# A change to a kernel

A Trainium2 kernel in raw Bass. Each change is traced through the code before it is run; then its result is given, and at the end why.

## The inputs

From the reference program:

~~~python
D_MODEL = 1024
BATCH = 1
SEQ = 256
DEPTH = 2
DEC_BATCH = 1
DEC_SEQ = 256
PAST_LEN = 128
HEAD_DIM = 64
N_Q_HEADS = 8
N_KV_HEADS = 2
Q_PER_KV = N_Q_HEADS // N_KV_HEADS
ATTN_WIDTH = N_Q_HEADS * HEAD_DIM
KV_WIDTH = N_KV_HEADS * HEAD_DIM
WINDOW = 128
ATTN_BLOCK = 128
KEY_SPAN = ATTN_BLOCK + 2 * WINDOW
ROPE_THETA = 10000.0
SSD_HEADS = 16
SSD_HEAD_DIM = 64
SSD_WIDTH = SSD_HEADS * SSD_HEAD_DIM
SSD_GROUPS = 2
SSD_HEADS_PER_GROUP = SSD_HEADS // SSD_GROUPS
SSD_STATE = 128
SSD_CONV = 5
SSD_CHUNK = 128
XBC_WIDTH = SSD_WIDTH + 2 * SSD_GROUPS * SSD_STATE
MIX_WIDTH = ATTN_WIDTH + SSD_WIDTH
IN_PROJ_WIDTH = ATTN_WIDTH + 2 * KV_WIDTH + SSD_WIDTH + XBC_WIDTH + 2 * SSD_HEADS
D_FF = 2816
FFN_CONV = 3
DEEPNORM_ALPHA = (2 * DEPTH) ** 0.25
DEEPNORM_BETA = (8 * DEPTH) ** -0.25
EPS = 1e-5
MASK_VALUE = -1e30
kernel_name = "hymba_style_bidir_ssd_swa_encoder"
_drawn_inputs = setup_inputs
def setup_inputs(seed: int = 0) -> dict:
    key = jax.random.key(seed)
    ks = jax.random.split(key, 24)
    f32 = jnp.float32
    nrm = lambda k, shape: jax.random.normal(k, shape, dtype=f32)
    dt0 = jnp.exp(jax.random.uniform(ks[9], (DEPTH, 2, SSD_HEADS), dtype=f32,
                                     minval=math.log(1e-3), maxval=math.log(1e-1)))
    return {
        "x_prompt": nrm(ks[0], (BATCH, SEQ, D_MODEL)),
        "x_sample": nrm(ks[1], (DEC_BATCH, DEC_SEQ, D_MODEL)),
        "ln_in_g": 1.0 + 0.02 * nrm(ks[2], (D_MODEL,)),
        "ln_in_b": 0.02 * nrm(ks[3], (D_MODEL,)),
        "w_in": nrm(ks[4], (DEPTH, D_MODEL, IN_PROJ_WIDTH)) * D_MODEL ** -0.5,
        "attn_sink": 0.5 * nrm(ks[5], (DEPTH, N_Q_HEADS)),
        "ssd_conv_w": nrm(ks[6], (DEPTH, SSD_CONV, XBC_WIDTH)) * SSD_CONV ** -0.5,
        "ssd_conv_b": 0.02 * nrm(ks[7], (DEPTH, XBC_WIDTH)),
        "ssd_a_log": jnp.log(jax.random.uniform(ks[8], (DEPTH, 2, SSD_HEADS), dtype=f32, minval=1.0, maxval=16.0)),
        "ssd_dt_bias": dt0 + jnp.log(-jnp.expm1(-dt0)),
        "ssd_d": 1.0 + 0.02 * nrm(ks[10], (DEPTH, SSD_HEADS)),
        "ssd_norm_g": 1.0 + 0.02 * nrm(ks[11], (DEPTH, SSD_WIDTH)),
        "w_out": nrm(ks[12], (DEPTH, MIX_WIDTH, D_MODEL)) * (MIX_WIDTH ** -0.5 * DEEPNORM_BETA),
        "ln1_g": 1.0 + 0.02 * nrm(ks[13], (DEPTH, D_MODEL)),
        "ln1_b": 0.02 * nrm(ks[14], (DEPTH, D_MODEL)),
        "w_up": nrm(ks[15], (DEPTH, D_MODEL, 2 * D_FF)) * D_MODEL ** -0.5,
        "ffn_conv_w": nrm(ks[16], (DEPTH, FFN_CONV, D_FF)) * FFN_CONV ** -0.5,
        "ffn_conv_b": 0.02 * nrm(ks[17], (DEPTH, D_FF)),
        "w_down": nrm(ks[18], (DEPTH, D_FF, D_MODEL)) * (D_FF ** -0.5 * DEEPNORM_BETA),
        "ln2_g": 1.0 + 0.02 * nrm(ks[19], (DEPTH, D_MODEL)),
        "ln2_b": 0.02 * nrm(ks[20], (DEPTH, D_MODEL)),
    }
def setup_inputs(seed=0):
    import zlib
    import numpy as np
    out = dict(_drawn_inputs(seed))
    spreads = {}
    factors = {'attn_sink': 8.0,
     'ssd_conv_b': 4.431,
     'ssd_d': 8.0,
     'ssd_norm_g': 6.741,
     'ffn_conv_b': 8.0}
    for name, (base, spread) in spreads.items():
        noise = np.random.default_rng([zlib.crc32(name.encode()), seed]).standard_normal(out[name].shape)
        drawn = base * np.exp(spread * noise) if base else spread * noise
        out[name] = __import__('jax').numpy.asarray(drawn.astype(out[name].dtype))
    for name, factor in factors.items():
        out[name] = (out[name] * factor).astype(out[name].dtype)
    return out
~~~

## The kernel

This version passes the check below. Parts that the changes do not touch are left out, as marked.

~~~python
from contextlib import ExitStack
import functools
import numpy as np
import concourse.bass as bass
from concourse import mybir
F32 = mybir.dt.float32
F32R = mybir.dt.float32r
ALU = mybir.AluOpType
ACT = mybir.ActivationFunctionType
AX_X = mybir.AxisListType.X
P = 128
DEPTH, D_MODEL, SEQ, NSEQ = 2, 1024, 256, 2
TOK = NSEQ * SEQ
BLK = 128
NBLK = TOK // BLK
HEAD = 64
QPK = 4
SSD_HEADS, SSD_WIDTH, STATE = 16, 1024, 128
HPG = 8
D_FF = 2816
CT = D_MODEL // P
FT = D_FF // P
ALPHA = (2 * DEPTH) ** 0.25
EPS = 1e-5
MASK = -1e30
SCALE = HEAD ** -0.5
U_DT = 0
U_K, U_V, U_Q = 1, 2, 3
U_CONV = 7
N_CONV = 12
U_Z = U_CONV + N_CONV
U_OUT = 27
N_OUT = 12
U_UP = U_OUT + N_OUT
U_DOWN = U_UP + 2 * FT
UNITS = U_DOWN + FT
RING = 5
AHEAD = RING - 1
BY_DMA = range(11, 31)
SILU_POOL = range(1, 4)
SQ = 32
LAST = 3
FINAL = 4
PM = {}
PF = {}
def _columns(table, widths):
    at = 0
    for name, w in widths:
        table[name] = (at, at + w)
        at += w
    return at
PM_W = _columns(PM, [("conv_w", N_CONV * 5), ("conv_b", N_CONV), ("norm_g", CT), ("sink", 8),
                     ("a_log", 32), ("dt_bias", 32), ("d_col", CT)])
PF_W = _columns(PF, [("conv_w", FT * 3), ("conv_b", FT), ("ln1_g", CT), ("ln1_b", CT),
                     ("ln2_g", CT), ("ln2_b", CT)])
CN = {}
CN_W = _columns(CN, [("ident", P), ("eps", 1), ("ln_g", CT), ("ln_b", CT), ("upper", P), ("lower", P), ("after", P),
                     ("before", P), ("cos", SEQ), ("sin", SEQ),
                     ("delta", HPG), ("neg_low", 1), ("is_a", 1), ("is_b", 1), ("a_of", 2), ("b_of", 2), ("cap_fwd", P), ("cap_bwd", P), ("fold", 32)])
PAIRS = [(g, t) for g in range(2) for t in range(NBLK)]
PRODS = [(i, kind) for i in range(len(PAIRS)) for kind in ("fwd", "bwd", "off")]
CN_HEAD = CN["upper"][0]
ATTN = [(t, m) for t in range(NBLK) for m in range(2)]
A0 = 8
AV_AT = {A0 + 6: 0, A0 + 9: 1}
CB_AT = {12: (0, 1), 13: (2,), 15: (3,)}
TOP = float(np.finfo(np.float32).max)
def mixer_schedule():
    steps = []
    for n in range(U_OUT):
        i = n - A0
        if n in AV_AT:
            steps += [("AVP", AV_AT[n])] + [("AV", 4 * AV_AT[n] + a) for a in range(4)]
        steps += [("G", n), ("E", n)]
        if n == 18:
            steps += [("SE", 0)]
        if U_Z <= n < U_OUT - 1:
            steps += [("SW", n - U_Z)]
        if 0 <= i < 8:
            steps += [("AS", i), ("AM", i)]
        if n - 1 - U_CONV in SILU_POOL:
            steps += [("SIL2", n - 1 - U_CONV)]
        if i == 8:
            steps += [("PT", 7), ("SIL2", n - 1 - U_CONV), ("XS", n - 1 - U_CONV)]
        j = n - 2 - U_CONV
        if n in CB_AT:
            steps += [("CB", c) for c in CB_AT[n]]
        if 4 <= j < N_CONV:
            steps += [("T", j)]
        if U_CONV < n < U_Z - 1:
            steps += [("SL", n - 1 + AHEAD)]
        if n == 1:
            steps += [("DTT", 0), ("SX", 0), ("ROT", 4), ("SP", 0)]
        if n == 3:
            steps += [("SP2", 0)]
# ... lines 96 to 171 left out
SCHED = mixer_schedule()
FIRST_BANK = 2
PAIR_BANK = (2, 0, 4, 6)
TP_BANKS = ((2, 3, 0, 1), (4, 5, 6, 7))
NORMS = 2 * DEPTH + 1
def unit_bank(n):
    return FIRST_BANK + n if n < 2 else n % 2
def trunk(nc, x_in, units, pm_d, pf_d, cn_d, gb_d, h_d, y_d):
    ctx = ExitStack()
    with ctx:
        def sb(name, shape, dt=F32):
            return ctx.enter_context(nc.sbuf_tensor(name, shape, dt))
        def sem(name):
            return ctx.enter_context(nc.semaphore(name))
        STEP = 2048
# ... lines 187 to 192 left out
        KB = 1024
        ARENA_KB = 106
# ... lines 195 to 211 left out
        def at(name, kb, shape, dtype=F32, start=None):
            return nc.alloc_sbuf_tensor_at(name, shape, dtype, offset=(base if start is None else start) + int(kb * KB))
# ... lines 214 to 226 left out
        sc = [at("sc0", 34, [P, QPK, SEQ]), at("sc1", 38, [P, QPK, SEQ])]
# ... lines 228 to 257 left out
        ps = ctx.enter_context(nc.psum_tensor("ps", [P, 8, 512], F32))
        def f(view):
            return view.bitcast(F32)
        def cst(name, lo=0, hi=None):
            a, b = CN[name]
            return cn[:, a + lo:(b if hi is None else a + hi)]
        def pmc(name, lo=0, hi=None):
            a, b = PM[name]
            return pm[:, a + lo:(b if hi is None else a + hi)]
# ... lines 267 to 273 left out
        link = sem("dve_link")
# ... lines 275 to 282 left out
        aux_full, t_evac, cb_done = sem("aux_full"), sem("t_evac"), sem("cb_done")
# ... lines 284 to 290 left out
        as_const, as_full, as_max = sem("as_const"), sem("as_full"), sem("as_max")
        as_exp, as_den, as_norm = sem("as_exp"), sem("as_den"), sem("as_norm")
        pt_done, ah_done, al_done = sem("pt_done"), sem("ah_done"), sem("al_done")
        rms_sq, rms_pair, rms_mm, rms_std = sem("rms_sq"), sem("rms_pair"), sem("rms_mm"), sem("rms_std")
# ... lines 295 to 309 left out
        def take(use, free, counted, key, releases, counts=True):
            use[key] = len(free)
            free.append(releases)
            if counts:
                counted[key] = len(counted) + 1
# ... lines 315 to 337 left out
        AUX_N = len(aux_counted)
        def aux_bank(key):
            return 6 + aux_use[key] % 2
        def wait_aux_free(eng, L, key):
            n = aux_use[key] - 2
            if n >= 0:
                for s, per, count in aux_free[n]:
                    eng.wait_ge(s, L * per + count)
        def wait_aux_full(eng, L, key):
            eng.wait_ge(aux_full, L * AUX_N + aux_counted[key])
        def unit(L, n):
            return L * UNITS + n
        def by_dma(m):
            return m < DEPTH * UNITS and m % UNITS in BY_DMA
        def splits(m):
            return sum(not by_dma(n) for n in range(m))
        def adds(m):
            return sum(by_dma(n) for n in range(m))
        def wait_split(eng, m):
            if by_dma(m):
                eng.wait_ge(low_added[m % RING], 16 * sum(by_dma(n) and n % RING == m % RING for n in range(m + 1)))
            else:
                eng.wait_ge(unit_split, splits(m + 1))
        def wait_high(eng, idx, s, j):
            eng.wait_ge(ln_hi, (idx * NSEQ + s) * 4 + j + 1)
        def wait_low(eng, idx, s, j):
            if idx == 0 and s == 0:
                eng.wait_ge(entry_low, j + 1)
            elif idx == 0:
                eng.wait_ge(h_low, j + 1)
            elif j < 2:
                eng.wait_ge(h_low, (idx * NSEQ + s) * 2 + j + 1)
            else:
                eng.wait_ge(h_lows, ((idx - 1) * NSEQ + s) * 2 + j - 1)
        def summed(idx, t):
            return idx * NBLK + max(idx - 1, 0) + t + 1 + (1 if idx and t == NBLK - 1 else 0)
        def transposed(s, c):
            return ps[:, TP_BANKS[s][c // 2], (c % 2) * SEQ:(c % 2 + 1) * SEQ]
        def pair_of(x, s, j):
            return x[:, 2 * j:2 * j + 2, token_cols(s)]
        def dt_raw(m):
            return raw[:, m % RING, 0:CT * 32].rearrange("p (c n) -> p c n", n=32)
        def dt_part(w, m, low):
            return w[:, m % RING, :].rearrange("p (c n) -> p c n", n=P)[:, :, 32 * low:32 * low + 32]
        def token_cols(s):
            return slice(s * SEQ, (s + 1) * SEQ)
        def valued(n):
            return ps[:, 4 + n % 4, 0:2 * QPK * SQ].rearrange("p (j t q) -> p j t q", j=QPK, q=SQ)
        def attended(x, n):
            b, a = divmod(n, 4)
            return x[:, 0:QPK, b * SEQ:(b + 1) * SEQ].rearrange("p j (t q) -> p j t q", t=2)[:, :, :, a * SQ:(a + 1) * SQ]
        def norm_columns(idx):
            if idx == 0:
                return cst("ln_g"), cst("ln_b")
            which = "ln1" if idx % 2 else "ln2"
            (g0, g1), (b0, b1) = PF[which + "_g"], PF[which + "_b"]
            return pf[:, g0:g1], pf[:, b0:b1]
        block = ctx.enter_context(nc.Block())
        @block.sync
        def _(sp_eng):
            def load(m):
                if m >= RING:
                    sp_eng.wait_ge(unit_used, m - RING + 1)
                if m % UNITS == U_DT:
                    sp_eng.dma_start(raw[:, m % RING, 0:CT * 32], units[m][:, 0:CT * 32]).then_inc(raw_loaded[m % RING], 16)
                else:
                    sp_eng.dma_start(raw[:, m % RING, :], units[m]).then_inc(raw_loaded[m % RING], 16)
            def load_gb(idx):
                sp_eng.dma_start(gb[:], gb_d[idx].unsqueeze(0).broadcast_to((P, 2, D_MODEL))).then_inc(gb_loaded, 16)
# ... lines 407 to 452 left out
            def lows(idx):
                for s in range(NSEQ):
                    first = idx == 0 and s == 0
                    for j in () if idx == 0 and s else range(4) if first else (2, 3):
                        pool.wait_ge(ln_hi, (idx * NSEQ + s) * 4 + j + 1)
                        nc.gpsimd.tensor_tensor(pair_of(hlo, s, j), hfm[:, 2 * j:2 * j + 2, :], f(pair_of(hhi, s, j)),
                                                ALU.subtract).then_inc(entry_low if first else h_lows, 1)
# ... lines 460 to 513 left out
        def _(act):
            A = nc.scalar.activation
            def split(m):
                if m < DEPTH * UNITS:
                    act.wait_ge(raw_loaded[m % RING], (m // RING) * 16 + 16)
                    if m % UNITS == U_DT:
                        A(dt_part(whi, m, 0), dt_raw(m), ACT.Copy).then_inc(unit_hi, 1)
                    else:
                        A(whi[:, m % RING, :], raw[:, m % RING, :], ACT.Copy).then_inc(unit_hi, 1)
                    if by_dma(m):
                        act.wait_ge(unit_hi, m + 1)
                        A(wlo[:, m % RING, :], f(whi[:, m % RING, :]), ACT.Copy, scale=-1.0).then_inc(low_minus, 1)
            def squares(idx, t):
                act.wait_ge(ln_mu, (idx - 1) * NBLK + t + 1)
                A(junk[:], hb[:, t, :], ACT.Square, bias=st[:, t, 1:2], accum_out=st[:, t, 2:3]).then_inc(ln_var, 1)
                act.wait_ge(ln_var, (idx - 1) * NBLK + t + 1)
                A(st[:, t, 3:4], st[:, t, 2:3], ACT.Sqrt, scale=1.0 / D_MODEL, bias=cst("eps")).then_inc(ln_std, 1)
            def root_first(t):
                act.wait_ge(ln_sum, t + 1)
                A(st[:, t, 3:4], st[:, t, 2:3], ACT.Sqrt, bias=cst("eps")).then_inc(ln_std, 1)
# ... lines 534 to 546 left out
            def high(idx, s, j):
                if j % 2:
                    act.wait_ge(fm_odd, (idx * NSEQ + s) * 4 + j + 1)
                else:
                    act.wait_ge(fm_even, (idx * NSEQ + s) * 4 + j + 2)
                A(pair_of(hhi, s, j), hfm[:, 2 * j:2 * j + 2, :], ACT.Copy).then_inc(ln_hi, 1)
            def highs(idx, s):
                wide(idx, s, 1)
                high(idx, s, 0)
                high(idx, s, 1)
                high(idx, s, 2)
                wide(idx, s, 3)
                high(idx, s, 3)
# ... lines 560 to 573 left out
            def root_table():
                A(spare[:], cst("eps"), ACT.Sqrt).then_inc(ln_table, 1)
# ... lines 576 to 590 left out
            for L in range(DEPTH):
                act.wait_ge(pm_loaded, L * 16 + 16)
                for what, i in SCHED:
# ... lines 594 to 598 left out
                    elif what == "E" and U_CONV <= i < U_Z:
# ... lines 600 to 603 left out
                        elif j == 0:
                            act.wait_ge(h_spilled, L * 16 + 16)
                        A(cv[:, j % 2, :], ps[:, i % 2, :], ACT.Identity, scale=pmc("conv_w", 5 * j + 2, 5 * j + 3),
                          bias=pmc("conv_b", j, j + 1)).then_inc(conv_center, 1)
                    elif what == "E" and i < U_Z:
# ... lines 609 to 621 left out
                    elif what == "E":
                        c = i - U_Z
                        act.wait_ge(unit_used, L * UNITS + i + 1)
                        if c >= 1:
                            act.wait_ge(zs_done, L * CT + c)
                        A(zt[:], ps[:, i % 2, :], ACT.Tanh, scale=0.5).then_inc(tanh_done, 1)
                    elif what == "SILU":
                        act.wait_ge(conv_taps, L * 4 * N_CONV + 4 * i + 4)
# ... lines 630 to 635 left out
                        if i in SILU_POOL:
                            A(dst, cv[:, i % 2, :], ACT.Tanh, scale=0.5).then_inc(tanh_raw, 1)
                            act.wait_ge(tanh_raw, L * len(SILU_POOL) + i - SILU_POOL[0] + 1)
                            A(dst, dst, ACT.Copy, bias=1.0).then_inc(conv_tanh, 1)
                        else:
                            A(dst, cv[:, i % 2, :], ACT.Tanh, scale=0.5).then_inc(conv_tanh, 1)
                    elif what == "SP":
                        act.wait_ge(dt_abs, L + 1)
                        A(sp[:, 2, :], sp[:, 1, :], ACT.Exp, scale=-1.0).then_inc(dt_exp, 1)
                        A(neg_a[:], pmc("a_log"), ACT.Exp).then_inc(dt_exp, 1)
                    elif what == "SP2":
                        act.wait_ge(dt_floor, L + 1)
# ... lines 648 to 656 left out
                    elif what == "T":
                        wait_aux_full(act, L, ("T", i))
                        A(xs_tm[:, :, (i - 4) * P:(i - 3) * P], ps[:, aux_bank(("T", i)), :].rearrange("p (t c) -> p t c", c=P),
                          ACT.Copy, scale=0.5).then_inc(t_evac, 1)
                    elif what == "CB":
                        wait_aux_full(act, L, (what, i))
                        src = ps[:, aux_bank((what, i)), :].rearrange("p (g b q) -> p g b q", g=2, q=P)
                        for own in (True, False):
                            t = i if own else i ^ 1
                            A(cb[:, 0 if own else 1, 2 * t:2 * t + 2, :], src[:, :, t % 2, :], ACT.Copy,
                              scale=0.25).then_inc(cb_done, 1)
                    elif what == "VT":
                        wait_aux_full(act, L, ("VT", 0))
                        A(v_tm[:], ps[:, aux_bank(("VT", 0)), :].rearrange("p (t c) -> p t c", c=P),
                          ACT.Copy).then_inc(v_done, 1)
                    elif what == "SE":
                        i, kind = PRODS[i]
                        k = 3 * i + ("fwd", "bwd", "off").index(kind)
                        if kind != "off":
                            act.wait_ge(capped, 2 * (L * 8 + i) + (2 if kind == "bwd" else 1))
                            e = e_bwd if kind == "bwd" else e_fwd[i % 2]
                            A(e[:], e[:], ACT.Exp).then_inc(exp_done, 1)
                        else:
                            act.wait_ge(seg_full, L * 8 + i + 1)
                            if i >= 2:
                                wait_aux_full(act, L, ("SD", i - 2))
                            b0 = 2 + 2 * (k % 2)
                            A(e_off[i % 2][:].rearrange("p h q -> p (h q)"),
                              ps[:, b0:b0 + 2, :].rearrange("p b n -> p (b n)"), ACT.Exp).then_inc(exp_done, 1)
                    elif what == "AX":
                        act.wait_ge(as_max, L * 8 + i + 1)
                        if i >= 2:
                            act.wait_ge(pt_done, L * 8 + i - 1)
                        for j in range(QPK):
                            A(sc[i % 2][:, j, :], ps[:, 2 + j // 2, (j % 2) * SEQ:(j % 2 + 1) * SEQ], ACT.Exp, scale=SCALE,
                              bias=ast[:, i % 2, 1, j:j + 1], accum_out=ast[:, i % 2, 3, j:j + 1])
                        A(ast[:, i % 2, 4, :], ast[:, i % 2, 2, :], ACT.Exp).then_inc(as_exp, 1)
                    elif what == "AV":
                        wait_aux_full(act, L, ("AVP", i // 4))
                        A(attended(ahi, i), valued(i), ACT.Copy).then_inc(ah_done, 1)
                    elif what == "SQ":
                        act.wait_ge(gated, L * 8 + (4 if i < 4 else 8))
                        if i >= 4:
                            act.wait_ge(rms_pair, L * 7 + (1 if i < 6 else 2))
                        A(sqr[i % 4][:], zs[:, i, :], ACT.Square).then_inc(rms_sq, 1)
                    elif what == "RS":
                        act.wait_ge(rms_pair, L * 7 + 7)
                        A(rms_hi[:], rms_sum[0][:], ACT.Copy).then_inc(rms_high, 1)
                    elif what == "RMS":
                        act.wait_ge(rms_mm, L + 1)
# ... lines 707 to 712 left out
                def glu(k):
# ... lines 714 to 716 left out
                    v0, _ = PF["conv_b"]
                    A(gcv[:], ps[:, bank, :], ACT.Identity, scale=pf[:, k * 3 + w0 + 1:k * 3 + w0 + 2],
                      bias=pf[:, k + v0:k + v0 + 1]).then_inc(glu_center, 1)
                    split(unit(L, n + AHEAD))
# ... lines 721 to 739 left out
        def _(pe):
            mm = nc.tensor.matmul
            def three(out, slot, cols, xhi, xlo, start, stop):
                mm(out, whi[:, slot, cols], xhi, start=start, stop=False)
                mm(out, whi[:, slot, cols], xlo, start=False, stop=False)
                return mm(out, wlo[:, slot, cols], xhi, start=False, stop=stop)
            def by_columns(slot, bank, between=None):
                for c in range(CT):
                    if between and c == CT // 2:
                        between()
                    last = three(ps[:, bank, :], slot, slice(c * P, (c + 1) * P), hhi[:, c, :], hlo[:, c, :],
                                 c == 0, c == CT - 1)
                last.then_inc(unit_used, 1)
            def values(L, b):
                pe.wait_ge(v_spread, (L + 1) * 256)
                pe.wait_ge(pt_done, L * 8 + 4 * b + 4)
                wait_aux_free(pe, L, ("AVP", b, "first"))
                wait_aux_free(pe, L, ("AVP", b))
                if b:
                    pe.wait_ge(al_done, L * 8 + 4)
                blocks = SEQ // SQ
                for kb in range(blocks):
                    for a in range(P // SQ):
                        rows = slice(a * SQ, (a + 1) * SQ)
                        for g in range(2):
                            last = mm(ps[g * HEAD:(g + 1) * HEAD, 4 + a, 0:2 * QPK * SQ],
                                      v_rep[rows, b * blocks + kb, g * HEAD:(g + 1) * HEAD],
                                      p_t[rows, :, kb, 2 * g:2 * g + 2, :, :],
                                      start=kb == 0, stop=kb == blocks - 1, skip_group_check=True)
                last.then_inc(aux_full, 1)
            def keep_warm(n, bank):
                for _ in range(n):
                    mm(ps[:, bank, 0:P], avg[:], avg[:], start=True, stop=True)
            def part(idx, used, n, s, kind, tiles):
                slot, bank = (used + n) % RING, (FIRST_BANK, FIRST_BANK + 1, 0)[n]
                for c in tiles:
                    x = (hlo if kind == "hi lo" else hhi)[:, c, token_cols(s)]
                    w = (wlo if kind == "lo hi" else whi)[:, slot, c * P:(c + 1) * P]
                    out = ps[:, bank, token_cols(s)]
                    if n == 0 and idx % 2 == 0:
                        out, w = ps[0:64, bank, token_cols(s)], whi[:, slot, c * P:c * P + 64]
                    stop = c == CT - 1 and kind == ("hi lo" if n == 0 and idx % 2 == 0 else "lo hi")
                    last = mm(out, w, x, start=c == 0 and kind == "hi hi", stop=stop, skip_group_check=True)
                    if s and stop:
                        last.then_inc(unit_used, 1)
# ... lines 785 to 869 left out
            def transposes(idx, t):
                s = t // 2
                pe.wait_ge(ln_normed, idx * NBLK + t + 1)
                pe.wait_ge(ln_sum, summed(idx, 2 * s + 1))
                for c in range(CT):
                    last = nc.tensor.transpose(transposed(s, c)[:, (t % 2) * BLK:(t % 2 + 1) * BLK],
                                               hb[:, t, c * P:(c + 1) * P], ident)
                last.then_inc(tp_full, 1)
            def three_rows(bank, slot, xhi, xlo, start, stop):
                t, half = divmod(bank, 2)
                rows, cols = slice(t * BLK, (t + 1) * BLK), slice(half * 512, (half + 1) * 512)
                mm(ps[:, bank, :], xhi[:, rows], whi[:, slot, cols], start=start, stop=False)
                mm(ps[:, bank, :], xlo[:, rows], whi[:, slot, cols], start=False, stop=False)
                return mm(ps[:, bank, :], xhi[:, rows], wlo[:, slot, cols], start=False, stop=stop)
            def by_rows(slot, xhi, xlo, start=False, before=None, banks=range(8), ends=True):
                for b in banks:
                    if before and b in before:
                        pe.wait_ge(*before[b])
                    last = three_rows(b, slot, xhi, xlo, start, False)
                if ends:
                    last.then_inc(unit_used, 1)
# ... lines 891 to 908 left out
            def final_units(units4, used):
                for t in range(NBLK):
                    for half in range(2):
                        for j, (slot, xhi, xlo) in enumerate(units4):
                            if t == 0 and half == 0:
                                wait_split(pe, used + j)
                            last = three_rows(2 * t + half, slot, xhi, xlo, False, j == FINAL - 1)
                        if half or t == NBLK - 1:
                            last.then_inc(acc_done, 1)
# ... lines 918 to 932 left out
            for L in range(DEPTH):
                for what, i in SCHED:
# ... lines 935 to 987 left out
                    elif what == "AA":
# ... lines 989 to 992 left out
                        for t in range(NBLK):
                            for d, w in enumerate(("upper", "lower")):
# ... lines 995 to 997 left out
                                logs = ln_dt[:, 2 * (2 * t + d):2 * (2 * t + d) + 2, :, :, :].rearrange("p m r s h -> p (m r s h)")
                                mm(out, sides, cst(w), start=True, stop=False, skip_group_check=True)
                                last = mm(out, logs, ident, start=False, stop=True, skip_group_check=True)
                        last.then_inc(aux_full, 1)
                    elif what == "AO":
                        wait_aux_free(pe, L, (what, i))
                        for t in range(NBLK):
# ... lines 1005 to 1008 left out
                            logs = ln_dt[:, 2 * (2 * t + d):2 * (2 * t + d) + 2, :, :, :].rearrange("p m r s h -> p (m r s h)")
                            mm(out, sides, cst("after" if d == 0 else "before"), start=True, stop=False,
                               skip_group_check=True)
                            last = mm(out, logs, ident, start=False, stop=True, skip_group_check=True)
                        last.then_inc(aux_full, 1)
                    elif what == "T":
# ... lines 1015 to 1021 left out
                    elif what == "CB":
# ... lines 1023 to 1025 left out
                        for g in range(2):
                            last = mm(ps[:, aux_bank((what, i)), g * SEQ:(g + 1) * SEQ], bc[:, g, i * BLK:(i + 1) * BLK],
                                      bc[:, 2 + g, b * SEQ:(b + 1) * SEQ], start=True, stop=True)
                        last.then_inc(aux_full, 1)
                    elif what == "VT":
# ... lines 1031 to 1036 left out
                    elif what == "SB":
                        g, t = PAIRS[i]
                        if i == 0:
                            pe.wait_ge(as_const, 1)
                            pe.wait_ge(own_done, L * 2 + 2)
                            pe.wait_ge(as_exp, L * 8 + 8)
                            pe.wait_ge(al_done, L * 8 + 8)
                        else:
# ... lines 1045 to 1048 left out
                        for d in range(2):
                            for n in range(2):
                                rows = slice(d * 64 + n * 32, d * 64 + n * 32 + 32)
                                last = mm(ps[:, 2 + 2 * ((3 * i + d) % 2) + n, :], own_w[rows, g, t, :],
                                          heads[t][rows, 4 * n:4 * n + 4, :].rearrange("p h q -> p (h q)"),
                                          start=True, stop=True)
                        last.then_inc(own_full, 1)
                    elif what == "SF":
# ... lines 1057 to 1060 left out
                        for n in range(2):
                            last = mm(ps[:, 2 + 2 * (i % 2) + n, :], off_w[:, g, t ^ 1, :],
                                      heads[t][:, 4 * n:4 * n + 4, :].rearrange("p h q -> p (h q)"), start=True, stop=True)
                        last.then_inc(seg_full, 1)
                    elif what == "SD":
# ... lines 1066 to 1070 left out
                        bank = aux_bank((what, i))
                        for c in range(4):
                            for own in (True, False):
                                for half in range(2):
                                    n = 2 * c + half
                                    at0 = (g * HPG + n) * HEAD
                                    w = e_fwd[i % 2] if own else e_off[i % 2]
                                    last = mm(ps[half * HEAD:(half + 1) * HEAD, bank, c * P:(c + 1) * P],
                                              xs_tm[:, t if own else t ^ 1, at0:at0 + HEAD], w[:, n, :],
                                              start=own, stop=not own, skip_group_check=True)
                        last.then_inc(aux_full, 1)
                    elif what == "AS":
                        t, m = ATTN[i]
                        if i < 2:
                            pe.wait_ge(rope_done, L * 5 + (5 if i else 3))
                        if i:
                            pe.wait_ge(as_exp, L * 8 + i)
                        for n in range(2):
                            for g in range(2):
                                rows = slice(g * HEAD, (g + 1) * HEAD)
                                last = mm(ps[:, 2 + g, n * SEQ:(n + 1) * SEQ],
                                          qk[rows, 2 * m + n, t * BLK:(t + 1) * BLK],
                                          qk[rows, 4, (t // 2) * SEQ:(t // 2 + 1) * SEQ], start=True, stop=True,
                                          skip_group_check=True)
                        last.then_inc(as_full, 1)
                    elif what == "RS":
                        wait_aux_free(pe, L, (what, i))
                        pe.wait_ge(rms_high, L + 1)
                        mm(ps[:, aux_bank((what, i)), :], avg_r[:], rms_hi[:], start=True, stop=False)
                        pe.wait_ge(rms_low, L + 1)
                        mm(ps[:, aux_bank((what, i)), :], avg_r[:], rms_lo[:], start=False, stop=True).then_inc(rms_mm, 1)
                first_units(2 * L + 1, unit(L, U_UP))
                for k in range(1, FT):
                    if k >= 4:
                        pe.wait_ge(glu_done, L * FT + k - 3)
                    for half in range(1 if k == 1 else 0, 2):
# ... lines 1107 to 1130 left out
        def _(dve):
            V = nc.vector
            def split(m):
                if m < DEPTH * UNITS and not by_dma(m):
                    dve.wait_ge(unit_hi, m + 1)
                    if m % UNITS == U_DT:
                        V.tensor_tensor(dt_part(whi, m, 1), dt_raw(m), f(dt_part(whi, m, 0)),
                                        ALU.subtract).then_inc(unit_split, 1)
                        return
                    V.tensor_tensor(wlo[:, m % RING, :], raw[:, m % RING, :], f(whi[:, m % RING, :]),
                                    ALU.subtract).then_inc(unit_split, 1)
            def gain(idx, h, i):
                t, row = i % NBLK, i // NBLK
                if i == 0:
                    dve.wait_ge(gb_loaded, idx * 16 + 16)
                if row:
                    dve.wait_ge(affined, idx * 2 * NBLK + t + 1)
                V.tensor_tensor(h[:, t, :], h[:, t, :], gb[:, row, :], ALU.add if row else ALU.mult).then_inc(affined, 1)
            def sums(idx, t):
                dve.wait_ge(acc_done, (idx - 1) * NBLK + t + 1)
                dve.wait_ge(affined, (idx - 1) * 2 * NBLK + NBLK + t + 1)
                h = ha if idx % 2 else hb
                V.scalar_tensor_tensor(out=hb[:, t, :].rearrange("p (b n) -> p b n", b=2),
                                       in0=h[:, t, :].rearrange("p (b n) -> p b n", b=2), scalar=ALPHA,
                                       in1=ps[:, 2 * t:2 * t + 2, :], op0=ALU.mult, op1=ALU.add,
                                       accum_out=st[:, t, 0:1]).then_inc(ln_sum, 1)
                dve.wait_ge(ln_sum, summed(idx, t))
                V.tensor_scalar(st[:, t, 1:2], st[:, t, 0:1], -1.0 / D_MODEL, None, ALU.mult).then_inc(ln_mu, 1)
# ... lines 1159 to 1174 left out
            def moments(t):
                for half in range(2):
                    dve.wait_ge(x_loaded[t], 16)
                    V.bn_stats(moms[:, t, half, :], hb[:, t, half * 512:(half + 1) * 512]).then_inc(ln_half, 1)
                dve.wait_ge(ln_half, 2 * t + 2)
                V.bn_aggr(st[:, t, 1:3], moms[:, t, :, :]).then_inc(ln_sum, 1)
            def normed_first(t):
                rstd(0, t)
                dve.wait_ge(ln_rstd, t + 1)
                if t == 1:
                    for half in range(2):
                        x = hb[:, t, half * 512:(half + 1) * 512]
                        V.tensor_scalar(x, x, st[:, t, 1:2], st[:, t, 3:4], ALU.subtract, ALU.mult).then_inc(
                            ln_normed if half else entry_cols, 1)
                else:
                    V.tensor_scalar(hb[:, t, :], hb[:, t, :], st[:, t, 1:2], st[:, t, 3:4], ALU.subtract,
                                    ALU.mult).then_inc(ln_normed, 1)
            def rstd(idx, t):
                dve.wait_ge(ln_std, idx * NBLK + t + 1)
                V.reciprocal(st[:, t, 3:4], st[:, t, 3:4]).then_inc(ln_rstd, 1)
            def normed(idx, t):
                rstd(idx, t)
                dve.wait_ge(ln_rstd, idx * NBLK + t + 1)
                V.tensor_scalar(hb[:, t, :], hb[:, t, :], st[:, t, 1:2], st[:, t, 3:4], ALU.add, ALU.mult).then_inc(ln_normed, 1)
# ... lines 1199 to 1211 left out
            def low(idx, s, j):
                dve.wait_ge(ln_hi, (idx * NSEQ + s) * 4 + j + 1)
                V.tensor_tensor(pair_of(hlo, s, j), hfm[:, 2 * j:2 * j + 2, :], f(pair_of(hhi, s, j)),
                                ALU.subtract).then_inc(h_low, 1)
# ... lines 1216 to 1256 left out
            count = [0]
            def chain(ins):
                count[0] += 1
                ins.then_inc(link, 1)
                dve.wait_ge(link, count[0])
            for L in range(DEPTH):
                dve.wait_ge(pm_loaded, L * 16 + 16)
                chain(V.tensor_scalar(less_sink[:], pmc("sink"), -1.0, None, ALU.mult))
                for what, i in SCHED:
# ... lines 1266 to 1297 left out
                    elif what == "SX":
                        X, AB = sp[:, 0, :], sp[:, 1, :]
# ... lines 1300 to 1304 left out
                        dve.wait_ge(dtx_done, L + 1)
                        V.scalar_tensor_tensor(out=AB, in0=X, scalar=-1.0, in1=X, op0=ALU.mult, op1=ALU.max).then_inc(dt_abs, 1)
                    elif what == "SP":
                        X, E_, DEN, U1, U2, PL, MX = (sp[:, n, :] for n in (0, 2, 3, 4, 5, 6, 7))
# ... lines 1309 to 1314 left out
                        for n in range(6, 0, -1):
                            chain(V.scalar_tensor_tensor(out=PL, in0=PL, scalar=1.0 / (2 * n + 1), in1=U2,
                                                         op0=ALU.add, op1=ALU.mult))
                        chain(V.scalar_tensor_tensor(out=PL, in0=PL, scalar=1.0, in1=U1, op0=ALU.add, op1=ALU.mult))
                        chain(V.tensor_scalar(MX, X, 0.0, None, ALU.max))
                        chain(V.scalar_tensor_tensor(out=dt[:].rearrange("p t c -> p (t c)"), in0=PL, scalar=2.0,
                                                     in1=MX, op0=ALU.mult, op1=ALU.add))
                        V.tensor_scalar(U1, dt[:].rearrange("p t c -> p (t c)"), 1e-6, None, ALU.max).then_inc(dt_floor, 1)
                        sides = la_sides[:, 0:512].rearrange("p (m r s h) -> p m r s h", r=2, s=2, h=8)
                        chain(V.tensor_tensor(U2.rearrange("p (t c) -> p t c", c=32), dt[:],
                                              neg_a[:].unsqueeze(1).broadcast_to((P, NBLK, 32)), ALU.mult))
                        for side in range(2):
# ... lines 1327 to 1329 left out
                    elif what == "SP2":
                        X, E_ = sp[:, 0, :], sp[:, 2, :]
# ... lines 1332 to 1360 left out
                    elif what == "ROT":
# ... lines 1362 to 1364 left out
                        dve.wait_ge(rope_swapped, L * 20 + 4 * n + 4)
                        chain(V.tensor_tensor(tt, tt, cst("sin").unsqueeze(1).broadcast_to((P, NSEQ, SEQ)), ALU.mult))
                        dve.wait_ge(proj_copied, L * 6 + (1 if i == 4 else 3 + i))
                        chain(V.tensor_tensor(x, x, cst("cos").unsqueeze(1).broadcast_to((P, NSEQ, SEQ)), ALU.mult))
                        V.tensor_tensor(qk[:, i, :], qk[:, i, :], ropet[n % 2][:], ALU.add).then_inc(rope_done, 1)
                    elif what == "SC":
# ... lines 1371 to 1400 left out
                                               op0=ALU.mult, op1=ALU.add).then_inc(y_sum, 1)
                    elif what == "SG":
                        g, t = PAIRS[i]
                        y = x_d[g][:, :, t * BLK:(t + 1) * BLK]
                        dve.wait_ge(y_sum, L * 8 + i + 1)
                        dve.wait_ge(zs_done, L * CT + 4 * g + 4)
                        z = zs[:, 4 * g:4 * g + 4, t * BLK:(t + 1) * BLK]
                        V.scalar_tensor_tensor(out=z, in0=y, scalar=0.5, in1=z, op0=ALU.mult, op1=ALU.mult).then_inc(gated, 1)
                    elif what == "AM":
                        t, m = ATTN[i]
                        dve.wait_ge(as_full, L * 8 + i + 1)
                        sink = pmc("sink", m * QPK, (m + 1) * QPK)
                        top, minus, sink_in = (ast[:, i % 2, n, :] for n in range(3))
                        less = less_sink[:, m * QPK:(m + 1) * QPK]
                        o = 1 - t % 2
                        other = ps[:, 2:4, :].rearrange("p b (j k) -> p (b j) k", k=SEQ)[:, :, o * P:(o + 1) * P]
                        chain(V.scalar_tensor_tensor(out=other, in0=cst("after" if t % 2 else "before").unsqueeze(1).broadcast_to((P, QPK, P)),
                                                     scalar=MASK / SCALE, in1=other, op0=ALU.mult, op1=ALU.add))
                        chain(V.tensor_reduce(top, ps[:, 2:4, :].rearrange("p b (j k) -> p (b j) k", k=SEQ), AX_X, ALU.max))
                        chain(V.scalar_tensor_tensor(out=minus, in0=top, scalar=-SCALE, in1=less, op0=ALU.mult, op1=ALU.min))
                        V.tensor_tensor(sink_in, sink, minus, ALU.add).then_inc(as_max, 1)
                    elif what == "AD":
                        dve.wait_ge(as_exp, L * 8 + i + 1)
                        if i >= 2:
                            dve.wait_ge(as_norm, 2 * (L * 8 + i - 1))
                        den = ast[:, i % 2, 5, :]
                        chain(V.tensor_tensor(den, ast[:, i % 2, 3, :], ast[:, i % 2, 4, :], ALU.add))
                        V.reciprocal(den, den).then_inc(as_den, 1)
                    elif what == "AV":
                        dve.wait_ge(ah_done, L * 8 + i + 1)
                        V.tensor_tensor(attended(alo, i), valued(i), f(attended(ahi, i)), ALU.subtract).then_inc(al_done, 1)
                    elif what == "PT":
                        t, m = ATTN[i]
                        dve.wait_ge(as_norm, 2 * (L * 8 + i) + 2)
                        if t >= 2:
                            wait_aux_full(dve, L, ("AVP", 0))
                        V.transpose(p_t[:, m, :, :, t % 2, :].rearrange("p k j q -> p j k q"),
                                    sc[i % 2][:].rearrange("p j (k q) -> p j k q", q=SQ)).then_inc(pt_done, 1)
                    elif what == "RP":
                        dve.wait_ge(rms_sq, L * CT + i + 1)
# ... lines 1441 to 1450 left out
                    elif what == "RMS":
                        dve.wait_ge(rms_std, L + 1)
                        chain(V.reciprocal(std[:], std[:]))
                        V.scalar_tensor_tensor(out=zs[:, 0, :], in0=zs[:, 0, :], scalar=pmc("norm_g", 0, 1), in1=std[:],
                                               op0=ALU.mult, op1=ALU.mult).then_inc(ssd_normed, 1)
# ... lines 1456 to 1468 left out
                def glu(k):
# ... lines 1470 to 1473 left out
                    dve.wait_ge(glu_center, L * FT + k + 1)
                    V.scalar_tensor_tensor(out=dst[:, :, 1:SEQ], in0=src[:, :, 0:SEQ - 1],
                                           scalar=pf[:, k * 3 + w0:k * 3 + w0 + 1],
                                           in1=dst[:, :, 1:SEQ], op0=ALU.mult, op1=ALU.add).then_inc(glu_taps, 1)
                    dve.wait_ge(glu_taps, (L * FT + k) * 2 + 1)
                    V.scalar_tensor_tensor(out=dst[:, :, 0:SEQ - 1], in0=src[:, :, 1:SEQ],
                                           scalar=pf[:, k * 3 + w0 + 2:k * 3 + w0 + 3],
                                           in1=dst[:, :, 0:SEQ - 1], op0=ALU.mult, op1=ALU.add).then_inc(glu_taps, 1)
                    split(unit(L, n + AHEAD))
                    dve.wait_ge(unit_used, unit(L, n) + 2)
# ... lines 1484 to 1538 left out
    def by_columns(w):
        n = w.shape[1] // P
        return w.reshape(CT, P, n, P).transpose(2, 1, 0, 3).reshape(n, P, D_MODEL)
    def channels(v):
        return v.reshape(-1, P).T
    def by_halves(v):
        return v.reshape(-1, 2, 2, 2, 4).transpose(0, 1, 3, 2, 4).reshape(-1, 32)
    def everywhere(v):
        return np.broadcast_to(v.reshape(1, -1), (P, v.size))
# ... lines 1548 to 1586 left out
def kernel(**inputs):
# ... lines 1588 to 1591 left out
    for name, a in lay_out(**{k: np.asarray(v) for k, v in inputs.items()}).items():
        a = np.ascontiguousarray(a)
        arrays[f"in_{name}"] = a
        args.append(nc.dram_tensor(f"in_{name}", a.shape, mybir.dt.from_np(a.dtype), kind="ExternalInput").ap())
    h_d = nc.dram_tensor("h_kept", (P, NBLK, D_MODEL), F32, kind="Internal").ap()
    y_d = nc.dram_tensor("out_y", (NBLK, P, D_MODEL), F32, kind="ExternalOutput").ap()
# ... lines 1598 to 1602 left out
~~~

## The check

Each version is built for the chip and then run in the instruction-level simulator with its race detector on. The run must end, and the outputs must be finite and agree with the reference within bounds. A version can fail by a data race, a semaphore race, a deadlock, NaN or inf, wrong values, a read of memory that it has not written, or a refusal by the build. The simulator fills memory that was never written with NaN and refuses most reads of bytes that still belong to an earlier tile.

## Change 1, to the kernel above

~~~diff
--- before.py
+++ after.py
@@ -76,8 +76,12 @@
             steps += [("SE", 0)]
         if U_Z <= n < U_OUT - 1:
             steps += [("SW", n - U_Z)]
+        if 0 <= i < 6 and i % 2 == 0:
+            steps += [("AS", i), ("AS", i + 1)]
+        elif i in (6, 7):
+            steps += [("AS", i)]
         if 0 <= i < 8:
-            steps += [("AS", i), ("AM", i)]
+            steps += [("AM", i)]
         if n - 1 - U_CONV in SILU_POOL:
             steps += [("SIL2", n - 1 - U_CONV)]
         if i == 8:
@@ -381,6 +385,8 @@
             return w[:, m % RING, :].rearrange("p (c n) -> p c n", n=P)[:, :, 32 * low:32 * low + 32]
         def token_cols(s):
             return slice(s * SEQ, (s + 1) * SEQ)
+        def score_bank(i):
+            return 4 if i in (1, 3, 5) else 2
         def valued(n):
             return ps[:, 4 + n % 4, 0:2 * QPK * SQ].rearrange("p (j t q) -> p j t q", j=QPK, q=SQ)
         def attended(x, n):
@@ -688,7 +694,7 @@
                         if i >= 2:
                             act.wait_ge(pt_done, L * 8 + i - 1)
                         for j in range(QPK):
-                            A(sc[i % 2][:, j, :], ps[:, 2 + j // 2, (j % 2) * SEQ:(j % 2 + 1) * SEQ], ACT.Exp, scale=SCALE,
+                            A(sc[i % 2][:, j, :], ps[:, score_bank(i) + j // 2, (j % 2) * SEQ:(j % 2 + 1) * SEQ], ACT.Exp, scale=SCALE,
                               bias=ast[:, i % 2, 1, j:j + 1], accum_out=ast[:, i % 2, 3, j:j + 1])
                         A(ast[:, i % 2, 4, :], ast[:, i % 2, 2, :], ACT.Exp).then_inc(as_exp, 1)
                     elif what == "AV":
@@ -1083,12 +1089,12 @@
                         t, m = ATTN[i]
                         if i < 2:
                             pe.wait_ge(rope_done, L * 5 + (5 if i else 3))
-                        if i:
+                        if i in (2, 4, 6, 7):
                             pe.wait_ge(as_exp, L * 8 + i)
                         for n in range(2):
                             for g in range(2):
                                 rows = slice(g * HEAD, (g + 1) * HEAD)
-                                last = mm(ps[:, 2 + g, n * SEQ:(n + 1) * SEQ],
+                                last = mm(ps[:, score_bank(i) + g, n * SEQ:(n + 1) * SEQ],
                                           qk[rows, 2 * m + n, t * BLK:(t + 1) * BLK],
                                           qk[rows, 4, (t // 2) * SEQ:(t // 2 + 1) * SEQ], start=True, stop=True,
                                           skip_group_check=True)
@@ -1413,10 +1419,11 @@
                         top, minus, sink_in = (ast[:, i % 2, n, :] for n in range(3))
                         less = less_sink[:, m * QPK:(m + 1) * QPK]
                         o = 1 - t % 2
-                        other = ps[:, 2:4, :].rearrange("p b (j k) -> p (b j) k", k=SEQ)[:, :, o * P:(o + 1) * P]
+                        scores = ps[:, score_bank(i):score_bank(i) + 2, :].rearrange("p b (j k) -> p (b j) k", k=SEQ)
+                        other = scores[:, :, o * P:(o + 1) * P]
                         chain(V.scalar_tensor_tensor(out=other, in0=cst("after" if t % 2 else "before").unsqueeze(1).broadcast_to((P, QPK, P)),
                                                      scalar=MASK / SCALE, in1=other, op0=ALU.mult, op1=ALU.add))
-                        chain(V.tensor_reduce(top, ps[:, 2:4, :].rearrange("p b (j k) -> p (b j) k", k=SEQ), AX_X, ALU.max))
+                        chain(V.tensor_reduce(top, scores, AX_X, ALU.max))
                         chain(V.scalar_tensor_tensor(out=minus, in0=top, scalar=-SCALE, in1=less, op0=ALU.mult, op1=ALU.min))
                         V.tensor_tensor(sink_in, sink, minus, ALU.add).then_inc(as_max, 1)
                     elif what == "AD":
~~~

### Trace

1. The diff, in order.
 - `mixer_schedule`: for i = n - 8, `("AS", i)` and `("AS", i+1)` are issued together at i = 0, 2, 4. AS 6 and AS 7 stay single. `("AM", i)` keeps its place, n = 8 to 15.
 - `score_bank(i)`: 4 for i in 1, 3, 5, else 2.
 - ACT "AX": the exponential reads PSUM banks `score_bank(i) + j // 2`.
 - PE "AS": the `as_exp` wait is kept only for i = 2, 4, 6, 7. The output bank is `score_bank(i) + g`.
 - DVE "AM": the masked half and the maximum use `scores`, banks 2-3 or 4-5.
 - No semaphore is added and no increment count changes.

2. Schedule by hand. n = 8: G 8, E 8, AS 0, AS 1, AM 0. n = 9: AM 1. n = 10: AS 2, AS 3, AM 2. n = 11: AM 3. n = 12: AS 4, AS 5, AM 4. n = 13: AM 5. n = 14: AS 6, AM 6. n = 15: AS 7, AM 7. Each index 0 to 7 appears once, in increasing order, so `as_full` value L*8+i+1 still names product i.

3. Does a new wait form a cycle? AS 1 at n = 8 waits for `rope_done` L*5+5. The rotations need `proj_copied`, which concerns the units 1 to 6; G 8 precedes AS 1 on PE, so those products are already issued. AM 0 waits only for `as_full` L*8+1, which AS 0 supplies before AS 1 blocks. The placement of the later rotations is left out, but a rotation behind AM 0 on DVE is still reachable. AS 2, 4 and 6 wait for `as_exp` values 2, 4, 6 at n = 10, 12, 14, as they did before. No cycle appears in the printed lines.

4. Are score banks reused safely among the score products?
 - AS 2 (banks 2-3) and AS 3 (banks 4-5) follow `as_exp` L*8+2: AX 0 and AX 1 have finished. The increment sits on the last ACT instruction of an AX, and the Trainium skill's PSUM page calls the ScalarE queue strict FIFO.
 - AX 1 itself waits for `as_max` 2, so AM 1's accesses are over too.
 - AS 4 and AS 5 follow `as_exp` 4: AX 2 and AX 3.
 - AS 6 follows 6, AS 7 follows 7. Both use banks 2-3.
 PE waits in order, so AS 3 and AS 5 inherit the wait in front of them. These pairs are closed.

5. Is `ast[:, i % 2]` or `sc[i % 2]` touched earlier? AM and AX keep their places. AX i still has `act.wait_ge(pt_done, L * 8 + i - 1)`; only PE runs ahead, and PE writes neither buffer. Closed.

6. Operands. Bank slices `4:6` rearrange to four runs of 256 fp32, as `2:4` did. Each matmul output is 256 columns, half of one bank, and DVE takes one tensor from PSUM with the mask from SBUF. Legal. The name `scores` is defined in the same branch before its reads.

7. Who else uses banks 4 and 5 in n = 8 to 17? Projection units use `n % 2`, banks 0-1. Auxiliary work in `aux_bank` uses 6 and 7. "SB" and "SF" use 2 to 5, but the first SB waits for `as_exp` L*8+8 and `al_done` L*8+8. That leaves `values` and the "AV" reads of its results behind it; `values` writes `ps[g * HEAD:(g + 1) * HEAD, 4 + a, ...]` for a = 0 to 3: banks 4, 5, 6, 7 on all 128 partitions. It is `("AVP", 0)` at n = 14 and `("AVP", 1)` at n = 17.

8. Position of AVP 0. At n = 14 PE issues `values` for AVP 0 within G 14, as the `between` of `by_columns`, and so before AS 6. AS 6's wait for `as_exp` 6, which would cover AX 5, therefore comes after these writes. AS 5, issued at n = 12, put scores in banks 4-5; AM 5 reads and writes them at n = 13, then AX 5 reads them.

9. Do AVP 0's own waits imply that AX 5 is finished?
 - `pe.wait_ge(pt_done, L * 8 + 4)`: PT 0 to PT 3. AX 5 itself waits for `pt_done` L*8+4, because i - 1 = 4. The same event releases both, so this wait puts PT 3 before AX 5, not AX 5 before AVP 0.
 - `v_spread` concerns the spread values, not scores.
 - `wait_aux_free` for the two AVP keys guards previous users of banks 6 and 7. From the printed schedule the nearest are CB 2 and T 4, both at n = 13. The exact `take` entries are left out.
 - `if b:` adds `al_done` only for AVP 1.

10. Could T 4's evacuation on ACT come after AX 5? The schedule from G to T at n = 13 is printed: AS/AM, SIL2, CB, T, with no AX among them. AX 5 needs AM 5's `as_max`, so AX 5 belongs after that stretch or in a later iteration. ACT then runs T 4's copy ahead of AX 5, and its `t_evac` says nothing about AX 5. The exact AX line is left out, yet no printed order places AX 5 ahead of that copy.

11. Does anything else in front of AVP 0 on PE reach AX 5? G 13 reuses bank 1, whose previous unit is 11, and takes unit 13, split well ahead. T 4 needs convolved channels. CB 2 needs `bc`. None of these printed dependencies is on scores. Before the change AS 5 was in banks 2-3, which AVP 0 does not touch, so no such wait was needed.

12. Effect: PE may write banks 4-5 while DVE's AM 5 or ACT's AX 5 still accesses them. The Trainium skill's PSUM page states that two engines on one bank and quadrant at once raise a collision and may return wrong data; semaphores must guard by bank. Overwritten scores would also give wrong probabilities, but the unordered access is met first.

13. The other odd products: AX 1 and AX 3 are covered before AVP 0 by `as_exp` 4 at AS 4. AVP 1 waits for `pt_done` L*8+8, which follows all AX. AS 1 at L = 1 takes banks 4-5 after G 8, whose inputs need the evacuated transposes of the preceding norm; parts of that chain are left out.

14. Weighing: semaphore counts, operands and the score-to-score reuse hold. The one fault is AVP 0 on banks 4-5 against AM 5 and AX 5, ordered only by `as_exp` 6 at a later PE instruction. The remaining doubt is a hidden auxiliary entry that might happen to order it. The forecast is a data race on PSUM.

Verdict before the run: it fails with a data race (chance of passing: 10 in 100).

### Result

The version failed with a data race.

~~~text
PsumBankConflict: PSUM bank conflict (core 0): PE WRITE(ps) and the earlier DVE READ(ps) both use PSUM bank 4, partitions 0-31, and nothing orders them: the earlier instruction is DVE instruction #153 and engine PE is only synchronized with DVE instructions through #151.
Prior Instruction I-9852 : DVE TensorReduce wait:S[dve_link]>=47 out=[dt.float32@ast_set+24:[[48, 128], [1, 4]]] in=[dt.float32@ps_set+2048:[[4096, 128], [256, 4], [1, 256]]] op=AluOpType.max axis=AxisListType.X  update:S[dve_link]++1
Current Instruction I-3175 :  PE Matmult wait:S[t_evac]>=1 out=[dt.float32@ps_set+2048:[[4096, 64], [1, 256]]] in=[dt.float32@p_t_72_set:[[4096, 32], [2048, 2], [1, 128]], dt.float32@v_rep_71_set:[[2048, 32], [1, 64]]] start_tensor_calc=True stop_tensor_calc=False tile_size=(32, 64) tile_position=(0, 0) 
~~~

## Trying a fix

Steps 8 to 12 found this fault. PE's Matmult of `values`, tile (32, 64), writes bank 4 while DVE's TensorReduce #153, the maximum of AM 5, is unordered: PE knows DVE only through #151. AVP 0 needs `as_exp` L*8+6 before its first write.

~~~diff
--- before.py
+++ after.py
@@ -760,4 +760,6 @@
                 pe.wait_ge(v_spread, (L + 1) * 256)
                 pe.wait_ge(pt_done, L * 8 + 4 * b + 4)
+                if b == 0:
+                    pe.wait_ge(as_exp, L * 8 + 6)
                 wait_aux_free(pe, L, ("AVP", b, "first"))
                 wait_aux_free(pe, L, ("AVP", b))
~~~

AX 5 follows AM 5 through `as_max`, so `as_exp` L*8+6 closes both accesses to banks 4-5; no count changes. The risk is a deadlock: PE now blocks in the middle of G 14. PT 4 waits for AVP 0, but the message shows AM 5 running ahead of AVP 0, so PT 4 stands behind AM 5. AX 5 likely stands at the end of n = 13; behind E 14 on ACT it would hang. A pass is likelier. Chance of passing: 78 in 100.

The patched version passed the check.

The run confirms that `as_exp` L*8+6 ahead of AVP 0 orders AM 5 and AX 5 before it without a deadlock; the patched version was not run on a chip. The forecast guessed at the left-out place of AX 5, and the run bears out that the new wait does not block it. The patch cures the fault and keeps every pair of the change. It gives up the overlap of AVP 0 with AX 5, for the products in banks 6-7 too.

## Why change 1 failed

The deciding rule is that of the Trainium skill's PSUM page: engines must be ordered by bank and quadrant. In the passing kernel all scores were in banks 2-3, which `values` never writes, so AVP 0 needed no wait on them. By that page the two accesses collide on a chip if they meet in time, and may then return wrong data; overwritten scores would also give wrong probabilities (not run).

The trace in hindsight. Steps 8 and 9 decided it, and what they say of AVP 0, AS 6 and AX 5 holds.

A detail is false. Step 10 gives the stretch from G to T at n = 13 as "AS/AM, SIL2, CB, T". There i = 5 and `n - 1 - U_CONV` is 5, outside `range(1, 4)`, so the printed steps are G, E, AM 5, CB 2, T 4, with neither AS nor SIL2. The conclusion stands.

Steps 3, 9, 10 and 13 leaned partly on left-out lines. The failing run settles the doubt in step 10 and the last step: no left-out auxiliary entry ordered AVP 0 after AM 5. The pass of the patched version supports steps 3 to 5 and 13 in the simulator.

To carry over. When PSUM work moves to other banks, list every other use of those banks, reads and writes alike, and check that something ahead of each use orders it after the earlier accesses by other engines; a wait that stands behind the use on its own queue does not.
